# A change to a kernel

A Trainium2 kernel in raw Bass. Each change is traced through the code before it is run; then its result is given, and at the end why.

## The inputs

From the reference program:

~~~python
D_MODEL = 1024
BATCH = 1
SEQ = 1024
DEPTH = 1
DEC_BATCH = 8
DEC_SEQ = 8
PAST_LEN = 4096
PAGE_SIZE = 128
N_HEADS = 8
HEAD_DIM = 64
N_KV_HEADS = 2
GROUP = N_HEADS // N_KV_HEADS
ATTN_DIM = N_HEADS * HEAD_DIM
KV_DIM = N_KV_HEADS * HEAD_DIM
N_IDX_HEADS = 4
IDX_DIM = 64
TOPK_MAX = 256
CONV_DIM = D_MODEL - ATTN_DIM
CONV_WIDTH = 3
MIX_DIM = ATTN_DIM + CONV_DIM
D_FF = 2816
PLE_DIM = 256
ROPE_THETA = 10000.0
RMS_EPS = 1e-6
Q_BLOCK = 128
_SPLITS = (ATTN_DIM, KV_DIM, KV_DIM, N_IDX_HEADS * IDX_DIM, IDX_DIM, N_IDX_HEADS, CONV_DIM, CONV_DIM, CONV_DIM)
PROJ_DIM = ATTN_DIM + 2 * KV_DIM + N_IDX_HEADS * IDX_DIM + IDX_DIM + N_IDX_HEADS + 3 * CONV_DIM
kernel_name = 'hybrid_dsa_shortconv_macaron_step'
_drawn_inputs = setup_inputs
def setup_inputs(seed: int = 0) -> dict:
    key = jax.random.key(seed)
    ks = jax.random.split(key, 32)
    f32 = jnp.float32
    n_pages = PAST_LEN // PAGE_SIZE
    n_pool = (DEC_BATCH * n_pages * 5) // 4
    def nrm(k, shape, scale):
        return jax.random.normal(k, shape, f32) * scale
    def gain(k, shape):
        return 1.0 + 0.05 * jax.random.normal(k, shape, f32)
    page_table = jax.random.permutation(ks[0], n_pool)[:DEC_BATCH * n_pages].reshape(DEC_BATCH, n_pages).astype(jnp.int32)
    return {
        'x_prompt': nrm(ks[1], (BATCH, SEQ, D_MODEL), 1.0),
        'x_sample': nrm(ks[2], (DEC_BATCH, DEC_SEQ, D_MODEL), 1.0),
        'cache_k': nrm(ks[3], (DEPTH, n_pool, PAGE_SIZE, N_KV_HEADS, HEAD_DIM), 1.0),
        'cache_v': nrm(ks[4], (DEPTH, n_pool, PAGE_SIZE, N_KV_HEADS, HEAD_DIM), 1.0),
        'cache_idx_k': nrm(ks[5], (DEPTH, n_pool, PAGE_SIZE, IDX_DIM), 1.0),
        'state_conv': nrm(ks[6], (DEPTH, DEC_BATCH, CONV_WIDTH - 1, CONV_DIM), 1.0),
        'page_table': page_table,
        'p_prompt': nrm(ks[7], (DEPTH, BATCH, SEQ, PLE_DIM), 1.0),
        'p_sample': nrm(ks[8], (DEPTH, DEC_BATCH, DEC_SEQ, PLE_DIM), 1.0),
        'g_ffn1': gain(ks[9], (DEPTH, D_MODEL)),
        'w1_gate': nrm(ks[10], (DEPTH, D_MODEL, D_FF), D_MODEL ** -0.5),
        'w1_up': nrm(ks[11], (DEPTH, D_MODEL, D_FF), D_MODEL ** -0.5),
        'w1_down': nrm(ks[12], (DEPTH, D_FF, D_MODEL), D_FF ** -0.5),
        'g_mix': gain(ks[13], (DEPTH, D_MODEL)),
        'w_in': nrm(ks[14], (DEPTH, D_MODEL, PROJ_DIM), D_MODEL ** -0.5),
        'conv_w': nrm(ks[15], (DEPTH, CONV_WIDTH, CONV_DIM), CONV_WIDTH ** -0.5),
        'w_out': nrm(ks[16], (DEPTH, MIX_DIM, D_MODEL), MIX_DIM ** -0.5),
        'g_ffn2': gain(ks[17], (DEPTH, D_MODEL)),
        'w2_gate': nrm(ks[18], (DEPTH, D_MODEL, D_FF), D_MODEL ** -0.5),
        'w2_up': nrm(ks[19], (DEPTH, D_MODEL, D_FF), D_MODEL ** -0.5),
        'w2_down': nrm(ks[20], (DEPTH, D_FF, D_MODEL), D_FF ** -0.5),
        'g_ple': gain(ks[21], (DEPTH, D_MODEL)),
        'w_ple_gate': nrm(ks[22], (DEPTH, D_MODEL, D_MODEL), D_MODEL ** -0.5),
        'w_ple_proj': nrm(ks[23], (DEPTH, PLE_DIM, D_MODEL), PLE_DIM ** -0.5),
        'g_final': gain(ks[24], (D_MODEL,)),
    }
def setup_inputs(seed=0):
    import zlib
    import numpy as np
    out = dict(_drawn_inputs(seed))
    spreads = {}
    factors = {'g_ffn2': 3.735, 'g_ple': 7.362}
    for name, (base, spread) in spreads.items():
        noise = np.random.default_rng([zlib.crc32(name.encode()), seed]).standard_normal(out[name].shape)
        drawn = base * np.exp(spread * noise) if base else spread * noise
        out[name] = __import__('jax').numpy.asarray(drawn.astype(out[name].dtype))
    for name, factor in factors.items():
        out[name] = (out[name] * factor).astype(out[name].dtype)
    return out
~~~

## The kernel

This version passes the check below. Parts that the changes do not touch are left out, as marked.

~~~python
import numpy as np
import concourse.bass as bass
from concourse import mybir
from contextlib import ExitStack
f32, f32r, bf16, i32 = mybir.dt.float32, mybir.dt.float32r, mybir.dt.bfloat16, mybir.dt.int32
fp16 = mybir.dt.float16
ALU, ACT, AX = mybir.AluOpType, mybir.ActivationFunctionType, mybir.AxisListType
D, FF = 1024, 2816
SEQ, NB, DT = 1024, 8, 8
NS = NB * DT
T = SEQ + NS
KT, FT = D // 128, FF // 128
# ... lines 13 to 33 left out
K_RING, V_RING = 3, 8
# ... lines 35 to 54 left out
def conv_part(t):
    return divmod(t - T_CONV, 3)
def weave(main, groups, first=0, last=None):
    near = lambda i: any(e[0] == "d" for e in main[i + 1:i + 3])
    spots = [i for i, e in enumerate(main) if e[0] == "p" and not near(i)][first:last]
    at = {}
    for k, g in enumerate(groups):
        at.setdefault(spots[min(len(spots) - 1, k * len(spots) // max(len(groups), 1))], []).extend(g)
# ... lines 63 to 67 left out
class Plan:
# ... lines 69 to 125 left out
        out = []
        for m in rows:
            w = self.weight("ring", N_IN + N_OUT + m)
            for c in CHUNKS[g]:
                out += self.product("pg", w, c, m) + self.product("pj", None, c, m) + [("sq", 4, c, m)]
        return out
    def norm(self, k, c, apart=False):
        groups = [[("sums", k, c)], [("diag", k, c)], [("spread", k, c)] + [("scale", k, c, m) for m in range(4)], [("scale", k, c, m) for m in range(4, KT)]]
        return groups if apart else [e for g in groups for e in g]
    def prompt(self, blocks):
        units = [(b, r) for b in blocks for r in range(8)]
        groups = []
        for s in range(len(units) + 2):
            now, one, two = [units[i] if 0 <= i < len(units) else None for i in (s, s - 1, s - 2)]
            qk = [("qk", *now, i) for i in range(len(qk_pieces(now[0])))] if now else []
            tr = [("ptr", *one, i) for i in range(len(page_groups(one[0])))] if one else []
            pv = [("pv", *two)] if two else []
            if s == 0:
                groups += [[("qb", now[0])], [], []]
            elif now and now[1] == 4 and now[0] + 1 in blocks:
                groups.append([("qb", now[0] + 1)])
            for i in range(max(len(qk), len(tr), 1)):
                groups.append(qk[i:i + 1] + (pv if i == 0 else []) + tr[i:i + 1])
        return groups
    def samples(self):
        logits, slot, at = [], {}, {}
        for ch in range(16):
            for i in range(5 if ch % 4 == 3 else 4):
                slot["kq", ch, i] = len(logits)
                logits.append((ch, i))
        piece = lambda k: ("kq", *divmod(k, 4))
        put = lambda s, e: at.setdefault(s, []).append(e)
        for ch in range(16):
            n = 5 if ch % 4 == 3 else 4
            end = slot["kq", ch, n - 1]
# ... lines 161 to 168 stand in the diff
            put(end, (1, ("smax", ch)))
            put(end + 1 + n, (2, ("ov", ch)))
            if ch % 4 == 3:
                put(end + 2, (5, ("vw", ch // 4)))
                put(end + 3, (5, ("vf", ch // 4)))
                put(end + 1 + n, (2.5, ("vo", ch // 4)))
        for k in range(K_RING, 64):
            s = slot[piece(k - K_RING)]
# ... lines 177 to 183 stand in the diff
    def order(self):
        squares = lambda k, c: [[("sq", k, c, m)] for m in range(KT)]
        flat = lambda groups: [e for g in groups for e in g]
        scales = lambda k, c, ms: [("scale", k, c, m) for m in ms]
        second = flat(squares(0, 1))
        ev = [("begin",)] + flat(squares(0, 0)) + [("weights", 0), ("sums", 0, 0), ("diag", 0, 0)] + second[:4] + [("spread", 0, 0)]
        ev += scales(0, 0, range(4)) + second[4:] + scales(0, 0, range(4, KT)) + [("weights", 1)]
        first = self.two_chunks(0, range(FT))
        ev += first[:1] + [("sums", 0, 1), ("diag", 0, 1)] + first[1:2] + [("spread", 0, 1)] + scales(0, 1, range(KT))
        first = first[2:]
        first = weave(first, [[("ga", i)] for i in range(NB * PAGES // 2)], 1, 140)
        ev += weave(first, squares(0, 2) + [[("sums", 0, 2)]], 20, 120)
        ev += self.down(0, PAIRS - 1, 0, 1)
        last = self.down(0, PAIRS - 1, 1, 1)
        ev += last[:6] + [("sums", 1, 0), ("diag", 1, 0)] + last[6:] + [("spread", 1, 0)] + [("scale", 1, 0, m) for m in range(KT)]
        ev += [("spill", 0), ("rtab", 0), ("il", 0), ("il", 1)]
        first = weave(self.in_proj(0), self.norm(1, 1, True), 0, 2)
        side = [[("iw", 0)], [("prep",)]] + [[("isc", 2, h, 0), ("isc", 2, h + 1, 0)] for h in (0, 2)]
        side += [[("isc", 3, h, 0), ("isc", 3, h + 1, 0)] for h in (0, 2)] + [[("wm",)], [("sil", 0)]]
        for kc in range(9):
            g = ([("sil", kc + 1)] if kc < 8 else []) + [("siw", kc)] + ([("il", kc + 2)] if kc + 2 < 8 else [])
            side.append(g)
        side[-1].append(("diag", 0, 2))
        side += [[("spread", 0, 2)] + [("scale", 0, 2, m) for m in range(4)], [("scale", 0, 2, m) for m in range(4, KT)], [("vtr", 0)]]
        side += [[("st", j)] for j in range(10)]
        ev += weave(first, side, 13, None)
        first = self.one_chunk(0)
        search = [[("st", j)] for j in range(10, 32)] + [[("sties", i)] for i in range(7)]
        groups = self.samples()
        for i in range(K_RING):
            search[2 + 2 * i] += groups[i]
        search[10] += [("qs",)] + groups[K_RING]
        groups = groups[K_RING + 1:]
        for j in range(32):
            groups[2 + 2 * j].append(("bt", "A", j))
# ... lines 219 to 222 left out
        first = weave(first, groups + units + [[], [("mix", 0)], [("back", 0)]], 45, -2)
# ... lines 224 to 312 left out
    def n(self, kind, *key):
        return self.count[kind][key]
# ... lines 315 to 362 left out
def program(nc, t_in, t_out, x_spill, idx_flat):
# ... lines 364 to 368 left out
    with ctx:
        def at(name, shape, dt, offset):
            return nc.alloc_sbuf_tensor_at(name, shape, dt, offset=16512 + offset)
        def sem(name):
            return ctx.enter_context(nc.semaphore(name))
        XA, XNA, XB, XNB, H, P, FREE = 63488, 81920, 118784, 135168, 167936, 180736, 197120
# ... lines 375 to 389 left out
        mxr, nb, rs, ri = [small[:, 8 + 2 * j:10 + 2 * j] for j in range(4)]
        mx2, cnt, reached, room = small[:, 24:28].rearrange("p (a b) -> p a b", b=2), small[:, 28:36], small[:, 36:38], small[:, 38:40]
        s_reached, s_other, eps = small[:, 40:41], small[:, 41:42], small[:, 42:43]
        smx = small[:, 43:53].rearrange("p (a b) -> p a b", b=5)
        s_low, s_sum, s_inv = small[:, 53:54], small[:, 54:55], small[:, 55:56]
        s_nb, s_l = [small[:, o:o + 8].rearrange("p (a b) -> p a b", b=4) for o in (16, 56)]
        s_w, s_f = small[:, 28:32], small[:, 32:36]
        cand, drop = [small_i[:, 2 * j:2 * j + 2] for j in range(2)]
        s_cand, s_with_bit, s_drop = [small_i[:, 6 + j:7 + j] for j in range(3)]
        raw = [at(f"raw{s}", [128, KT, 128], f32, 38912 + 4096 * s) for s in range(2)]
        hi = {("w", s): at(f"w_hi{s}", [128, KT, 128], f32r, 6144 + 4096 * s) for s in range(RING)}
        lo = {("w", s): at(f"w_lo{s}", [128, KT, 128], f32r, 22528 + 4096 * s) for s in range(RING)}
        hi.update({("d", s): at(f"d_hi{s}", [128, KT, 128], f32r, 47104 + 4096 * s) for s in range(2)})
        lo.update({("d", s): at(f"d_lo{s}", [128, KT, 128], f32r, 55296 + 4096 * s) for s in range(2)})
        tb = [at(f"tb{i}", [128, WIDTH[0]], f32, 47104 + 2304 * i) for i in range(4)]
        rope = [at(f"rope{g}", [128, 2, WIDTH[g]], f32, 56320) for g in range(2)]
        x = [at("xa", [128, KT, WIDTH[0]], f32, XA), at("xb", [128, KT, WIDTH[1]], f32, XB)]
        attn = [at("attn_a", [128, 4, WIDTH[0]], f32, XA), at("attn_b", [128, 4, WIDTH[1]], f32, XB)]
        convf = [at("convf_a", [128, 4, WIDTH[0]], f32, XA + 9216), at("convf_b", [128, 4, WIDTH[1]], f32, XB + 8192)]
        xn_hi = [at("xna_hi", [128, KT, WIDTH[0]], f32r, XNA), at("xnb_hi", [128, KT, WIDTH[1]], f32r, XNB)]
        xn_lo = [at("xna_lo", [128, KT, WIDTH[0]], f32r, XNA + 18432), at("xnb_lo", [128, KT, WIDTH[1]], f32r, XNB + 16384)]
        xnf = [at("xna_f", [128, KT, WIDTH[0]], f32, XNA + 18432), at("xnb_f", [128, KT, WIDTH[1]], f32, XNB + 16384)]
        h_hi = [at("ha_hi", [128, 2, WIDTH[0]], f32r, H), at("hb_hi", [128, 2, WIDTH[1]], f32r, H)]
        h_lo = [at("ha_lo", [128, 2, WIDTH[0]], f32r, H + 4608), at("hb_lo", [128, 2, WIDTH[1]], f32r, H + 4096)]
        silu = [at("silu_a", [128, WIDTH[0]], f32, H + 9216), at("silu_b", [128, WIDTH[1]], f32, H + 8192)]
        sq = [at(f"sq{s}", [128, 512], f32, FREE + 2048 * s) for s in range(3)]
        ssq = [at("ssq_a", [128, WIDTH[0]], f32, FREE + 6144), at("ssq_b", [128, WIDTH[1]], f32, FREE + 8448)]
        diag_free, diag_h = at("diag", [128, 4, 128], f32, FREE + 10496), at("diag_h", [128, 4, 128], f32, 60928)
        sel_raw = at("sel_raw", [128, 2, 256], f32, FREE + 12544)
        iqT = [at("iqT_a", [128, 2, WIDTH[0]], f32, H), at("iqT_b", [128, 2, WIDTH[1]], f32, H + 3584)]
        vT = [at("vT_a", [128, WIDTH[0]], f32, H + 4608), at("vT_b", [128, WIDTH[1]], f32, H + 7680)]
        iwT = [at("iwT_a", [128, WIDTH[0]], f32, H + 4608), at("iwT_b", [128, WIDTH[1]], f32, H + 7680)]
        ikT = at("ikT", [128, SEQ], f32, P)
        kT_hi, kT_lo = at("kT_hi", [128, SEQ], f32r, P + 4096), at("kT_lo", [128, SEQ], f32r, P + 8192)
        V = at("V", [128, 8, 128], f32, P + 12288)
# ... lines 425 to 431 stand in the diff
                  4: at("score4", [128, 640], f32, FREE), 5: at("score5", [128, 768], f32, FREE + 2560),
                  6: at("score6", [128, 896], f32, FREE + 5632), 7: at("score7", [128, 1024], f32, FREE + 9216)}
        S0 = at("S0", [128, HW], f32, FREE)
        s_hits = at("s_hits", [128, HW], bf16, FREE + 8224)
        smask = at("smask", [128, HW], bf16, FREE + 8448)
        s_cands, s_drops, s_extra = at("s_cands", [128, 32], i32, FREE + 12352), at("s_drops", [128, 32], i32, FREE + 12480), at("s_extra", [128, 8], f32, FREE + 12608)
        b_cands, b_drops, b_extra = at("b_cands", [128, 32], i32, FREE + 15360), at("b_drops", [128, 32], i32, FREE + 15488), at("b_extra", [128, 8], f32, FREE + 15616)
        idxp = [at(f"idxp{s}", [128, 4, 512], f32, XNB + 8192 * s) for s in range(2)]
        R = [at(f"R{s}", [128, 2, 512], f32, XNB + 16384 + 4096 * s) for s in range(2)]
        iqbd = at("iqbd", [128, 4, 64], f32, XNB + 24576)
        WT = at("WT", [128, 2, 128], f32, XNB + 25600)
# ... lines 443 to 449 stand in the diff
        equal = [at("equal_a", [128, 512], bf16, XNA + 17152), at("equal_b", [128, 1024], bf16, FREE + 13312)]
        ties = [at("ties_a", [128, 512], fp16, XNA + 18176), at("ties_b", [128, 1024], fp16, XNB + 28928)]
        Sx = [[at(f"Sx_a{s}", [128, 512], f32, XNA + 2048 * s) for s in range(2)], [at(f"Sx_b{s}", [128, 1024], f32, XNB + 4096 * s) for s in range(2)]]
        PT = [[at(f"PT_a{s}", [128, 4, 128], f32, XNA + 4096 + 2048 * s) for s in range(2)],
              [at(f"PT_b{s}", [128, 8, 128], f32, XNB + 8192 + 4096 * s) for s in range(2)]]
        q_at = (XNA + 8192, XNB + 16384)
        qb_hi = [[at(f"qb_hi{g}{s}", [128, 4, 128], f32r, q_at[g] + 4096 * s) for s in range(2)] for g in range(2)]
        qb_lo = [[at(f"qb_lo{g}{s}", [128, 4, 128], f32r, q_at[g] + 4096 * s + 2048) for s in range(2)] for g in range(2)]
        inv = [at("inv_a", [128, 128], f32, XNA + 16384), at("inv_b", [128, 128], f32, XNB + 24576)]
        above = at("above", [128, HW], bf16, XNA + 6144)
        cum = at("cum", [128, HW], fp16, XNA + 10272)
        Sa = [at(f"Sa{s}", [128, 1024 + NS * s], f32, FREE + 4096 * s) for s in range(2)]
        qs_hi, qs_lo, qs_f = [at(name, [128, 4, 192], dt, XNA + o) for name, dt, o in (("qs_hi", f32r, 25088), ("qs_lo", f32r, 28160), ("qs_f", f32, 28160))]
        Oc = at("Oc", [128, 4, 128], f32, XNA + 31232)
        wide = at("wide", [128, 4, 128], f32, XNA + 33280)
        new_f = at("new_f", [128, NB, DT], f32, XNA + 35328)
        mask_new = at("mask_new", [128, NS], bf16, XNA + 35584)
        res = at("res", [128, 128], f32, XNA + 35712)
        diag_s = at("diag_s", [128, 4, 128], f32, XNA + 33280)
        pages = at("pages", [128, 4 * (V_RING + K_RING), 128], f32, XNA)
        k_tile, v_tile = (lambda n: 4 * (V_RING + n % K_RING)), (lambda n: 4 * (n % V_RING))
        slot_of = lambda tile: pages[:, tile:tile + 4, :].rearrange("p (b r) n -> p b (r n)", b=2)
        kv_k = [slot_of(k_tile(s)) for s in range(K_RING)]
        kv_kr = [at(f"kv_kr{s}", [128, 2, 256], f32r, XNA + 16384 + 2048 * s) for s in range(K_RING)]
        kv_v = [slot_of(v_tile(s)) for s in range(V_RING)]
        pe_hi = [[at(f"pe_hi{g}{kt}", [128, WIDTH[g]], f32r, P + (0, 9216)[g] + 4 * WIDTH[g] * kt) for kt in range(2)] for g in range(2)]
        pe_lo_at = ((P + 4608, P + 6912), (P + 13312, FREE + 12544))
        pe_lo = [[at(f"pe_lo{g}{kt}", [128, WIDTH[g]], f32r, pe_lo_at[g][kt]) for kt in range(2)] for g in range(2)]
        pe_raw = [[at(f"pe_raw{g}{kt}", [128, WIDTH[g]], f32, pe_lo_at[g][kt]) for kt in range(2)] for g in range(2)]
        ps = ctx.enter_context(nc.psum_tensor("ps", [128, 8, 512], f32))
        gain = lambda k, kt: consts[:, k * KT + kt:k * KT + kt + 1]
        tap = lambda j, w: consts[:, 40 + 3 * j + w:41 + 3 * j + w]
        causal8, own8 = consts[64:128, 52:60], consts[64:128, 60:68]
        bank = lambda pn, c: ps[:, pn % PROD, 0:CH[c][1]]
        own = lambda c: slice(CH[c][0], CH[c][0] + CH[c][1])
        h_at = lambda c, s: (slice(None), s, own(c))
        def sc(b):
            return scores[b][:, :]
        def hits_of(name, j):
            return hits if name != "B1" else early_hits if j < EARLY else late_hits
        memset_done, consts_loaded, rest_loaded, sel_ready = sem("memset_done"), sem("consts_loaded"), sem("rest_loaded"), sem("sel_ready")
        x_loaded = [[sem(f"x_loaded{c}{j}") for j in range(2)] for c in range(3)]
        loaded, hi_done, lo_done = [sem(f"loaded{s}") for s in range(2)], sem("hi_done"), sem("lo_done")
        prod_done, silu_done, hmul_done, hhi_done, h_ready = sem("prod_done"), sem("silu_done"), sem("hmul_done"), sem("hhi_done"), sem("h_ready")
        down_done, acc_done = sem("down_done"), sem("acc_done")
        sq_done, ssq_done, sums_done, rms_done, recip_done = sem("sq_done"), sem("ssq_done"), sem("sums_done"), sem("rms_done"), sem("recip_done")
        diag_done, spread_done, xnf_done, xn_hi_done = sem("diag_done"), sem("spread_done"), sem("xnf_done"), sem("xn_hi_done")
        xn_pool, xn_dve = sem("xn_pool"), sem("xn_dve")
        idx_gathered, idx_loaded = sem("idx_gathered"), [sem(f"idx_loaded{s}") for s in range(2)]
        x_spilled, rope_loaded = [sem(f"x_spilled{g}") for g in range(2)], [sem(f"rope_loaded{g}") for g in range(2)]
        in_act, in_dve, rope_mul, rope_done = sem("in_act"), sem("in_dve"), sem("rope_mul"), sem("rope_done")
        k_hi_done, k_ready, k_stored, stored = sem("k_hi_done"), sem("k_ready"), sem("k_stored"), sem("stored")
        conv_step, conv_summed, conv_done = sem("conv_step"), sem("conv_summed"), sem("conv_done")
        iw_t, iw_copied, prep_zero, prep_done, wm_t, wm_ready = sem("iw_t"), sem("iw_copied"), sem("prep_zero"), sem("prep_done"), sem("wm_t"), sem("wm_ready")
        idx_mm, idx_relu, idx_acc = sem("idx_mm"), sem("idx_relu"), sem("idx_acc")
        si_mm, si_relu, si_w, si_evac, s0_pad = sem("si_mm"), sem("si_relu"), sem("si_w"), sem("si_evac"), sem("s0_pad")
# ... lines 506 to 511 left out
        kv_loaded = [sem(f"kv_loaded{s}") for s in range(K_RING)]
        K_hi_done, K_ready, s_mm, s_evac, s_step, s_nbias, s_exp = sem("K_hi_done"), sem("K_ready"), sem("s_mm"), sem("s_evac"), sem("s_step"), sem("s_nbias"), sem("s_exp")
# ... lines 514 to 540 left out
        def _(sp):
# ... lines 542 to 612 left out
            def kv_load(k):
# ... lines 614 to 617 left out
                if k >= K_RING:
                    sp.wait_ge(s_mm, n("kq", *divmod(k - K_RING, 4)))
                if k >= V_RING:
                    sp.wait_ge(s_pv, n("vp", *divmod(k - V_RING, 4)))
                for b in range(2):
                    for r in range(2):
                        kt, vt, page = k_tile(k) + 2 * b + r, v_tile(k) + 2 * b + r, numbers[4 * (k % 4) + 2 * b + r]
                        dma(pages[:, vt:kt + 1:kt - vt, :], t_in["vk_pages"][bass.ds(page, 1)].rearrange("o p (a n) -> (o p) a n", a=2)).then_inc(kv_loaded[k % K_RING], 16)
# ... lines 626 to 641 left out
            does = {"begin": begin, "ld": next_load, "ga": gather, "il": index_keys, "spill": spill, "rtab": rope_table, "p": product,
                    "kl": kv_load, "back": back, "pe": embed, "y": result}
# ... lines 644 to 650 left out
        def _(pool):
            g_ = nc.gpsimd
            def begin():
                g_.memset(ones[:, :], 1.0)
                g_.memset(eps[:, :], 1e-6).then_inc(memset_done, 1)
                g_.memset(iqbd[:, :, :], 0.0).then_inc(prep_zero, 1)
            def split(l):
                slot, name = plan.items[l]
                pool.wait_ge(hi_done, l + 1)
                g_.tensor_tensor(lo[slot][:, :, :], raw[l % 2][:, :, :], hi[slot][:, :, :].bitcast(f32), ALU.subtract).then_inc(lo_done, 1)
            def scale(k, c, m):
                if k < 4 and m in POOL_LO:
                    g = GROUP[c]
                    pool.wait_ge(xn_hi_done, n("xn_hi", k, c, m))
                    g_.tensor_tensor(xn_lo[g][:, m, own(c)], xnf[g][:, m, own(c)], xn_hi[g][:, m, own(c)].bitcast(f32), ALU.subtract).then_inc(xn_pool, 1)
            def product(pn, half):
                kind, w, c, key = products[pn]
                if kind != "in" or half < PARTS[c] - 1 or key[0] != T_K:
                    return
                g, (o, k) = GROUP[c], CH[c]
                first, at_ = FIRST[c], PPOS[c]
                pool.wait_ge(k_hi_done, c + 1)
                z = tb[2]
                if c == 0:
                    g_.tensor_tensor(kn_lo[:, :], z[:, 0:NS], kn_hi[:, :].bitcast(f32), ALU.subtract)
                g_.tensor_tensor(kT_lo[:, at_:at_ + k - first], z[:, o + first:o + k], kT_hi[:, at_:at_ + k - first].bitcast(f32), ALU.subtract).then_inc(k_ready, 1)
            def pad(kc):
                if kc == 0:
                    pool.wait_ge(xnf_done, n("scale", 1, 1, KT - 1))
                    g_.memset(S0[0:64, HALF:HW], NEG).then_inc(s0_pad, 1)
            def queries(b):
                g = group(b)
                pool.wait_ge(q_hi_done, n("qb", b))
                g_.tensor_tensor(qb_lo[g][b % 2][:, :, :], attn[g][:, :, lcol(b):lcol(b) + 128], qb_hi[g][b % 2][:, :, :].bitcast(f32), ALU.subtract).then_inc(q_ready, 1)
            def sample_queries():
                pool.wait_ge(prod_done, last_in[0] + 1)
                pool.wait_ge(rope_done, n("rope", T_V - 1, 0))
                g_.memset(qs_f[:, :, :], 0.0).then_inc(qs_step, 1)
                pool.wait_ge(qs_step, 1)
                for gg in range(4):
                    for h in range(2):
                        for b in range(2):
                            src = attn[0][64 * h:64 * h + 64, gg, 0:NS].rearrange("p (q b t) -> p q b t", b=2, t=DT)
                            last = g_.tensor_copy(qs_f[64 * h:64 * h + 64, :, 128 * b + 32 * h + 8 * gg:128 * b + 32 * h + 8 * gg + 8], src[:, :, b, :])
                last.then_inc(qs_step, 1)
                pool.wait_ge(qs_step, 2)
                g_.tensor_copy(qs_hi[:, :, :], qs_f[:, :, :]).then_inc(qs_step, 1)
                pool.wait_ge(qs_step, 3)
                g_.tensor_tensor(qs_lo[:, :, :], qs_f[:, :, :], qs_hi[:, :, :].bitcast(f32), ALU.subtract).then_inc(qs_ready, 1)
            def keys(ch, i):
# ... lines 701 to 707 stand in the diff
                    g_.tensor_tensor(xn_lo[g][:, 4 + j, :], convf[g][:, j, :], xn_hi[g][:, 4 + j, :].bitcast(f32), ALU.subtract).then_inc(mixc_ready, 1)
            def embed(g):
                for kt in range(2):
                    pool.wait_ge(pe_hi_done, 2 * g + kt + 1)
                    last = g_.tensor_tensor(pe_lo[g][kt][:, :], pe_raw[g][kt][:, :], pe_hi[g][kt][:, :].bitcast(f32), ALU.subtract)
                last.then_inc(pe_ready, 1)
            does = {"begin": begin, "sp": split, "scale": scale, "p": product, "sil": pad, "qb": queries, "qs": sample_queries,
                    "ks": keys, "mix": mix, "pe": embed}
            for e in events:
                if e[0] in does:
                    does[e[0]](*e[1:])
        @block.scalar
        def _(act):
            A = nc.scalar.activation
            def begin():
                act.dma_start(x[0][:, 4:8, own(0)], t_in["x_in"][:, 4:8, 0:CH[0][1]]).then_inc(x_loaded[0][1], 16)
                act.dma_start(x[0][:, 4:8, own(1)], t_in["x_in"][:, 4:8, CH[1][0]:WIDTH[0]]).then_inc(x_loaded[1][1], 16)
                for dst, src in ((ptab[:, :], "page_table"), (conv_st[:, :, :, :], "conv_state"), (wgt[:, :, :], "wgt_sel"),
                                 (bits[:, :], "bits"), (sel_raw[:, :, :], "sel")):
                    act.dma_start(dst, t_in[src]).then_inc(rest_loaded, 16)
                for j in range(2):
                    act.dma_start(x[1][:, 4 * j:4 * j + 4, :], t_in["x_in"][:, 4 * j:4 * j + 4, BASE[1]:T]).then_inc(x_loaded[2][j], 16)
            def split(l):
                slot, name = plan.items[l]
                act.wait_ge(loaded[l % 2], 16 * (l // 2 + 1))
                if name[0] == "w":
                    if name[1] >= RING:
                        act.wait_ge(prod_done, plan.last_use[name[1] - RING] + 1)
                elif name[0] == "d":
                    f, g, pair = name[1:4]
                    if pair:
                        act.wait_ge(down_done, n("down", f, pair - 1, CHUNKS[g][-1], KT - 1))
                    elif (f, g) != (0, 0):
                        act.wait_ge(down_done, n("down", *((f, PAIRS - 1, 1) if g else (f - 1, PAIRS - 1, 2)), KT - 1))
                    if pair == 0 and (f, g) in ((0, 1), (1, 0)):
# ... lines 743 to 748 left out
                A(hi[slot][:, :, :], raw[l % 2][:, :, :], ACT.Copy).then_inc(hi_done, 1)
# ... lines 750 to 764 left out
            def sums(k, c):
                if (k, c) == (0, 2):
                    act.wait_ge(rest_loaded, 80)
                    A(sel[:, :, :].rearrange("p (a b) m -> p a (b m)", a=2), sel_raw[:, :, :], ACT.Copy).then_inc(sel_ready, 1)
# ... lines 769 to 772 left out
            def scale(k, c, m):
                if k < 4:
                    g = GROUP[c]
                    act.wait_ge(xnf_done, n("scale", k, c, m))
                    A(xn_hi[g][:, m, own(c)], xnf[g][:, m, own(c)], ACT.Copy).then_inc(xn_hi_done, 1)
            def product(pn, half):
# ... lines 779 to 789 left out
                elif kind == "up":
# ... lines 791 to 793 left out
                    A(h_hi[g][h_at(c, j % 2)], z, ACT.Copy).then_inc(hhi_done, 1)
# ... lines 795 to 802 left out
            def projected(pn, t, c, g, z):
                o, k = CH[c]
                if t < T_V:
# ... lines 806 to 809 left out
                    if t == T_IK:
                        for q in range(2):
                            A(zt[64 * q:64 * q + 64, own(c)], z[0:64], ACT.Copy)
                        A(iwT[g][64:96, own(c)], z[64:96], ACT.Copy)
                    for q in range(4):
                        src = (32 * (q ^ 1)) % (64 if t == T_IK else 128)
                        last = A(swp[32 * q:32 * q + 32, own(c)], z[src:src + 32], ACT.Copy)
                    last.then_inc(in_act, 1)
                    if t == T_K:
                        first, at_ = FIRST[c], PPOS[c]
                        act.wait_ge(rope_done, n("rope", t, c))
                        if c == 0:
                            A(kn_hi[:, :], tb[2][:, 0:NS], ACT.Copy)
                        A(kT_hi[:, at_:at_ + k - first], tb[2][:, o + first:o + k], ACT.Copy).then_inc(k_hi_done, 1)
                elif t == T_V:
                    act.wait_ge(prod_done, pn + 1)
                    act.wait_ge(iw_copied, g + 1)
                    A(vT[g][:, own(c)], z, ACT.Copy).then_inc(in_act, 1)
                elif conv_part(t)[1] == 0:
# ... lines 829 to 833 left out
                    A(tb[0][:, own(c)], z, ACT.Copy).then_inc(in_act, 1)
# ... lines 835 to 847 left out
            def sample_scores(kc):
# ... lines 849 to 852 left out
                A(S0[64 * half:64 * half + 64, o:o + k], ps[64 * half:64 * half + 64, 7, 0:k], ACT.Copy).then_inc(si_evac, 1)
# ... lines 854 to 860 left out
                    act.wait_ge(b_cand_ready, q)
                    A(hits_of(name, j)[b][:, :], sc(b), ACT.Sign, bias=b_cands[:, j:j + 1].bitcast(f32), scale=-1.0,
                      accum_out=b_extra[:, 0:1]).then_inc(b_signs_added, 1)
            def values(g):
                act.wait_ge(v_t, g + 1)
                A(V[:, 4 * g:4 * g + 4, :].rearrange("p a b -> p (a b)"), ps[:, 5, :], ACT.Copy).then_inc(v_copied, 1)
                if g == 0:
                    A(vn[:, :], ps[0:NS, 7, 0:128], ACT.Copy).then_inc(v_copied, 1)
            def queries(b):
                g = group(b)
                if b == 0:
                    act.wait_ge(s_pv, total("vp"))
                act.wait_ge(prod_done, last_in[g] + 1)
                act.wait_ge(rope_done, n("rope", T_V - 1, CHUNKS[g][-1]))
                if b - 2 in BLOCKS[g]:
                    act.wait_ge(qk_done, n("qk", b - 2, 7, len(qk_pieces(b - 2)) - 1))
                A(qb_hi[g][b % 2][:, :, :], attn[g][:, :, lcol(b):lcol(b) + 128], ACT.Copy).then_inc(q_hi_done, 1)
            def logits(b, r, i):
                if i + 1 < len(qk_pieces(b)):
                    return
                g, s = group(b), r % 2
                u, k = n("pv", b, r), 128 * (b + 1)
                act.wait_ge(nb_done, u)
                A(Sx[g][s][:, 0:k], Sx[g][s][:, 0:k], ACT.Exp, bias=nb[:, s:s + 1], scale=0.125, accum_out=rs[:, s:s + 1]).then_inc(exp_done, 1)
            def transposed(b, r, i):
                g = group(b)
                o, k = page_groups(b)[i]
                if i == 0:
                    u = n("pv", b, r)
                    act.wait_ge(ri_done, u)
                    wait(act, pv_done, u - 2)
                    A(dg[:, r % 2, :], ident[:, 0, :], ACT.Copy, scale=ri[:, r % 2:r % 2 + 1]).then_inc(dg_done, 1)
                act.wait_ge(tr_done, n("ptr", b, r, i))
                wait(act, pv_done, n("pv", b, r) - 2)
                A(PT[g][r % 2][:, o:o + k, :].rearrange("p a b -> p (a b)"), ps[:, 6, 0:128 * k], ACT.Copy).then_inc(pt_done, 1)
            def keys(ch, i):
# ... lines 897 to 905 stand in the diff
                act.wait_ge(s_nbias, ch + 1)
                A(Sa[ch % 2][:, 0:m], Sa[ch % 2][:, 0:m], ACT.Exp, bias=s_nb[:, p % 2, cc:cc + 1], scale=0.125, accum_out=s_l[:, p % 2, cc:cc + 1]).then_inc(s_exp, 1)
            def sample_transposed(ch, i):
                k = n("vt", ch, i)
                act.wait_ge(s_tr, k)
                wait(act, s_pv, k - 2)
                s = (k - 1) % 2
                if i < 4:
                    A(PTs[s][:, :, :].rearrange("p a b -> p (a b)"), ps[:, 6, 256 * s:256 * s + 256], ACT.Copy).then_inc(s_pt, 1)
                else:
                    A(PTs[s][0:NS, 0, :], ps[0:NS, 6, 256 * s:256 * s + 128], ACT.Copy).then_inc(s_pt, 1)
            def shares(p):
                act.wait_ge(s_lowest, p + 1)
                A(s_w[:, :], s_nb[:, p % 2, :], ACT.Exp, bias=s_low[:, :], scale=-1.0).then_inc(s_weight, 1)
            def mix(g):
                act.wait_ge(conv_done, n("conv", 3, CHUNKS[g][-1]))
                act.wait_ge(o_done, n("o", BLOCKS[g][-1], 7))
                if g == 0:
                    act.wait_ge(s_o, 4)
                for j in range(4):
                    A(xn_hi[g][:, j, :], attn[g][:, j, :], ACT.Copy).then_inc(mix_hi, 1)
                    A(xn_hi[g][:, 4 + j, :], convf[g][:, j, :], ACT.Copy).then_inc(mix_hi, 1)
            def embed(g):
                act.wait_ge(pe_loaded[g], 32)
                for kt in range(2):
                    A(pe_hi[g][kt][:, :], pe_raw[g][kt][:, :], ACT.Copy).then_inc(pe_hi_done, 1)
            does = {"begin": begin, "sp": split, "sq": square, "sums": sums, "scale": scale, "p": product, "isc": index_logits, "st": sample_signs, "bt": signs,
                    "sil": sample_logits, "siw": sample_scores, "vtr": values, "qb": queries, "qk": logits, "ptr": transposed,
                    "ks": keys, "smax": weights, "vt": sample_transposed, "vw": shares, "mix": mix, "pe": embed}
            for e in events:
                if e[0] in does:
                    does[e[0]](*e[1:])
        @block.vector
        def _(dve):
            v = nc.vector
            steps = {}
# ... lines 942 to 967 left out
            def scale(k, c, m):
# ... lines 969 to 972 left out
                if k < 4 and m in DVE_LO:
                    kt = DVE_LO[m]
                    dve.wait_ge(xn_hi_done, n("xn_hi", k, c, kt))
                    v.tensor_tensor(xn_lo[g][:, kt, own(c)], xnf[g][:, kt, own(c)], xn_hi[g][:, kt, own(c)].bitcast(f32), ALU.subtract).then_inc(xn_dve, 1)
            def product(pn, half):
# ... lines 978 to 981 left out
                if kind == "up":
# ... lines 983 to 988 left out
                    v.tensor_tensor(h_lo[g][h_at(c, j % 2)], z, h_hi[g][h_at(c, j % 2)].bitcast(f32), ALU.subtract).then_inc(h_ready, 1)
# ... lines 990 to 1128 left out
            def threshold_bit(name, j):
# ... lines 1130 to 1134 left out
                count(hits, SEARCH[name], cand[:, :].bitcast(f32), ALU.is_ge)
# ... lines 1136 to 1186 left out
            def places_left(name):
                count(late_hits if name == "B1" else hits, SEARCH[name], cand[:, :].bitcast(f32), ALU.is_gt)
# ... lines 1189 to 1322 left out
            def sample_logits(ch, i):
                q = n("kq", ch, i)
                h = 256 * ((q - 1) % 2)
                k = 256 if i < 4 else NS
                dve.wait_ge(s_mm, q)
# ... lines 1328 to 1330 left out
            def sample_max(ch):
                p, cc = divmod(ch, 4)
                i = 4 if cc == 3 else 3
                dve.wait_ge(s_evac, n("kq", ch, i))
# ... lines 1335 to 1351 left out
            def sample_out(p):
# ... lines 1353 to 1356 left out
                step(v.tensor_reduce(res[:, :], wide[:, :, :].rearrange("p a b -> p b a"), axis=AX.X, op=ALU.add), s_step)
                for b2 in range(2):
                    for h in range(2):
                        rows, cols, tok = slice(64 * h, 64 * h + 64), 64 * b2 + 32 * h, 16 * p + 8 * b2
                        last = v.tensor_copy(attn[0][rows, :, tok:tok + 8], res[rows, cols:cols + 32].rearrange("p (g t) -> p g t", t=DT))
                last.then_inc(s_o, 1)
            def mix(g):
                for j in range(4):
                    dve.wait_ge(mix_hi, 8 * g + 2 * j + 1)
                    v.tensor_tensor(xn_lo[g][:, j, :], attn[g][:, j, :], xn_hi[g][:, j, :].bitcast(f32), ALU.subtract).then_inc(mixa_ready, 1)
            does = {"begin": begin, "sq": square, "sums": sums, "diag": diagonals, "scale": scale, "p": product, "d": add,
                    "iw": head_weights, "prep": prepare, "wm": head_matrix, "isc": index_scores, "bt": threshold_bit,
                    "exact": exact_level, "room": places_left, "ties": number_ties, "pick": choose, "st": sample_bit, "sties": sample_choice, "qk": logits, "ptr": inverse,
                    "pv": attended, "kq": sample_logits, "smax": sample_max, "ov": sample_part, "vw": sample_lowest, "vf": sample_shares, "vo": sample_out, "mix": mix}
# ... lines 1371 to 1374 left out
        def _(pe):
# ... lines 1376 to 1480 left out
            def head_weights(g):
                pe.wait_ge(in_act, n("in_act", in_at[T_IK, CHUNKS[g][-1]]))
                pe.wait_ge(consts_loaded, 32)
                if g:
                    pe.wait_ge(s_evac, total("kq"))
# ... lines 1486 to 1539 left out
            def logits(b, r, i):
                g, (rows, tile) = group(b), q_rows(r)
                o, k = qk_pieces(b)[i]
                if r == 0 and i == 0:
# ... lines 1544 to 1546 left out
                    if b == 0:
                        pe.wait_ge(s_evac, total("kq"))
# ... lines 1549 to 1555 left out
                    if b == 0:
                        pe.wait_ge(s_o, 4)
                    else:
                        pe.wait_ge(xnf_done, n("scale", 2, 1, KT - 1))
                pe.wait_ge(exp_done, n("pv", b, r))
                wait(pe, pt_done, q - 1)
                for j in range(k):
                    last = transpose(ps[:, 6, 128 * j:128 * j + 128], Sx[g][r % 2][:, 128 * (o + j):128 * (o + j) + 128], ident[:, 0, :])
                last.then_inc(tr_done, 1)
            def attend(b, r):
                g, (rows, tile) = group(b), q_rows(r)
                if r == 0 and b == 0:
                    pe.wait_ge(si_evac, 9)
                if r == 0 and b == 4:
                    pe.wait_ge(rms_done, n("sums", 2, 1))
                pe.wait_ge(pt_done, n("ptr", b, r, len(page_groups(b)) - 1))
                if r % 2 == 0:
                    wait(pe, o_done, n("o", b, r + 1) - 1)
                c0 = 256 * (tile % 2)
                for j in range(b + 1):
                    mm(ps[rows, 7, c0:c0 + 128], V[:, j, rows], PT[g][r % 2][:, j, :], start=j == 0, stop=j == b)
                pe.wait_ge(dg_done, n("dg", b, r))
                mm(ps[rows, 7, c0 + 128:c0 + 256], ones[:, 0:64], dg[:, r % 2, :], start=True, stop=True).then_inc(pv_done, 1)
            def sample_qk(ch, i):
                (p, cc), q = divmod(ch, 4), n("kq", ch, i)
                h = 256 * ((q - 1) % 2)
                if q == 1:
                    pe.wait_ge(qs_ready, 1)
                    pe.wait_ge(smask_ready, 1)
                    pe.wait_ge(sel_ready, 1)
                    pe.wait_ge(v_copied, 2)
                wait(pe, s_evac, q - 1)
                k = 256 if i < 4 else NS
                out = ps[:, 5, h:h + k]
                for b in range(2):
# ... lines 1591 to 1597 stand in the diff
                half = cc // 2 if i < 4 else 1
                rows = slice(64 * half, 64 * half + 64)
                o = 1024 * (cc % 2) + 256 * i
                mask = smask[rows, o:o + 256] if i < 4 else mask_new[rows, :]
                mm(out, sel[rows, 2 * p:2 * p + 2, :], mask, start=False, stop=True).then_inc(s_mm, 1)
            def sample_transposes(ch, i):
                k = n("vt", ch, i)
                pe.wait_ge(s_exp, ch + 1)
                wait(pe, s_pt, k - 1)
                wait(pe, s_wide, total_spreads[0])
                s = (k - 1) % 2
                if i < 4:
                    for j in range(2):
                        last = transpose(ps[:, 6, 256 * s + 128 * j:256 * s + 128 * j + 128], Sa[ch % 2][:, 256 * i + 128 * j:256 * i + 128 * j + 128], ident[:, 0, :])
                else:
                    last = transpose(ps[0:NS, 6, 256 * s:256 * s + 128], Sa[ch % 2][:, 1024:1024 + NS], ident[:, 0, :])
                last.then_inc(s_tr, 1)
            def sample_values(ch, i):
                k = n("vp", ch, i)
                s = (k - 1) % 2
                end = 4 if ch % 4 == 3 else 3
                pe.wait_ge(s_pt, k)
                if i == 0:
                    wait(pe, s_ov, ch)
                    if ch == 0:
                        pe.wait_ge(si_evac, 9)
                if i == 4:
                    mm(ps[:, 7, 0:128], vn[:, :], PTs[s][0:NS, 0, :], start=False, stop=True, skip_group_check=True).then_inc(s_pv, 1)
                    return
                for j in range(2):
                    for b in range(2):
                        last = mm(ps[:, 7, 64 * b:64 * b + 64], kv_v[(4 * ch + i) % V_RING][:, b, 128 * j:128 * j + 128], PTs[s][:, j, 64 * b:64 * b + 64],
                                  start=i == 0 and j == 0 and b == 0, stop=i == end and j == 1 and b == 1, skip_group_check=True)
                last.then_inc(s_pv, 1)
            total_spreads = [0]
# ... lines 1633 to 1641 left out
            does = {"begin": begin, "p": product, "d": down, "sums": sums, "spread": spread, "iw": head_weights, "wm": head_matrix,
                    "isc": index_logits, "sil": sample_logits, "siw": sample_scores, "vtr": values, "qk": logits, "ptr": transposes,
                    "pv": attend, "kq": sample_qk, "vt": sample_transposes, "vp": sample_values, "vo": sample_spread}
# ... lines 1645 to 1647 left out
def kernel(**inputs):
# ... lines 1649 to 1709 left out
    res = run_bass_kernel_spmd(nc, [{"in_" + k: a for k, a in arrays.items()}], core_ids=[0]).results[0]
    y = res["out_y"].transpose(2, 1, 0).reshape(T, D)
    k, v, ik = (res["out_" + n].T for n in ("k", "v", "ik"))
    conv = res["out_conv"]
# ... lines 1714 to 1718 left out
~~~

## The check

Each version is built for the chip and then run in the instruction-level simulator with its race detector on. The run must end, and the outputs must be finite and agree with the reference within bounds. A version can fail by a data race, a semaphore race, a deadlock, NaN or inf, wrong values, a read of memory that it has not written, or a refusal by the build. The simulator fills memory that was never written with NaN and refuses most reads of bytes that still belong to an earlier tile.

## Change 1, to the kernel above

~~~diff
--- before.py
+++ after.py
@@ -161,8 +161,8 @@
             for i in range(n):
                 s = slot["kq", ch, i]
                 put(s, (0, ("kq", ch, i)))
-                if i < 4 and (ch, i) != (15, 3):
-                    put(s, (-1, ("ks", *divmod(4 * ch + i + 1, 4))))
+                if i < 4 and 4 * ch + i < 62:
+                    put(s, (4, ("ks", *divmod(4 * ch + i + 2, 4))))
                 put(end + 1 + i, (3, ("vt", ch, i)))
                 put(end + 2 + i, (1, ("vp", ch, i)))
                 slot["vp", ch, i] = end + 2 + i
@@ -177,7 +177,7 @@
             if k >= V_RING:
                 s = max(s, slot[("vp", *divmod(k - V_RING, 4))])
             put(s, (5, ("kl", k)))
-        groups = [[("kl", k)] for k in range(K_RING)] + [[("ks", 0, 0)]]
+        groups = [[("kl", k)] for k in range(K_RING)] + [[("ks", 0, 0), ("ks", 0, 1)]]
         for s in range(max(at) + 1):
             groups.append([e for rank, e in sorted(at.get(s, []), key=lambda a: a[0])])
         return groups
@@ -425,7 +425,7 @@
         vn = at("vn", [NS, 128], f32, P + 14336)
         kn_hi, kn_lo = at("kn_hi", [128, NS], f32r, P + 14848), at("kn_lo", [128, NS], f32r, P + 15104)
         ik_s = at("ik_s", [128, NS], f32, P + 15360)
-        K_hi = [at("K_hi0", [128, 2, 256], f32r, P + 2048), at("K_hi1", [128, 2, 256], f32r, P + 10240)]
+        K_hi = [at("K_hi0", [128, 2, 256], f32r, P + 2048), at("K_hi1", [128, 2, 256], f32r, P + 10240), at("K_hi2", [128, 2, 256], f32r, XNA + 22528)]
         PTs = [at(f"PTs{s}", [128, 2, 128], f32, P + 6144 + 1024 * s) for s in range(2)]
         scores = {0: at("score0", [128, 128], f32, FREE + 12640), 1: at("score1", [128, 256], f32, FREE + 13152),
                   2: at("score2", [128, 384], f32, FREE + 14176), 3: at("score3", [128, 512], f32, H + 10752),
@@ -443,7 +443,7 @@
         Wm = at("Wm", [128, 2, 64], f32, XNB + 26624)
         ikn = at("ikn", [128, 4, DT], f32, XNB + 27136)
         rl = [at("rl_a", [128, 2, 512], f32, XNB + 27264), at("rl_b", [128, 2, 448], f32, H)]
-        hits = {2: at("hits2", [128, 384], bf16, XNA + 22528), 3: at("hits3", [128, 512], bf16, XNA + 23296),
+        hits = {2: at("hits2", [128, 384], bf16, 4704), 3: at("hits3", [128, 512], bf16, 4704),
                 6: at("hits6", [128, 896], bf16, XNB + 25088), 7: at("hits7", [128, 1024], bf16, XNB + 26880)}
         early_hits = {4: at("hits4_early", [128, 640], bf16, H), 5: at("hits5_early", [128, 768], bf16, H + 1280)}
         late_hits = {4: at("hits4_late", [128, 640], bf16, XNB + 25088), 5: at("hits5_late", [128, 768], bf16, XNB + 26368)}
@@ -701,7 +701,7 @@
                 k = n("ks", ch, i)
                 s = (k - 1) % K_RING
                 pool.wait_ge(K_hi_done, k)
-                g_.tensor_tensor(kv_kr[s][:, :, :], kv_k[s], K_hi[(k - 1) % 2][:, :, :].bitcast(f32), ALU.subtract).then_inc(K_ready, 1)
+                g_.tensor_tensor(kv_kr[s][:, :, :], kv_k[s], K_hi[(k - 1) % K_RING][:, :, :].bitcast(f32), ALU.subtract).then_inc(K_ready, 1)
             def mix(g):
                 for j in range(4):
                     pool.wait_ge(mix_hi, 8 * g + 2 * j + 2)
@@ -897,9 +897,9 @@
                 k = n("ks", ch, i)
                 s = (k - 1) % K_RING
                 act.wait_ge(kv_loaded[s], 64 * ((k - 1) // K_RING + 1))
-                if k > 2:
-                    act.wait_ge(s_mm, n("kq", *divmod(k - 3, 4)))
-                A(K_hi[(k - 1) % 2][:, :, :], kv_k[s], ACT.Copy).then_inc(K_hi_done, 1)
+                if k > K_RING:
+                    act.wait_ge(s_mm, n("kq", *divmod(k - 1 - K_RING, 4)))
+                A(K_hi[(k - 1) % K_RING][:, :, :], kv_k[s], ACT.Copy).then_inc(K_hi_done, 1)
             def weights(ch):
                 p, cc = divmod(ch, 4)
                 m = 1024 + (NS if cc == 3 else 0)
@@ -1591,7 +1591,7 @@
                     if i < 4:
                         j = n("ks", ch, i)
                         pe.wait_ge(K_ready, j)
-                        k_hi, k_lo = K_hi[(j - 1) % 2][:, b, :], kv_kr[(j - 1) % K_RING][:, b, :]
+                        k_hi, k_lo = K_hi[(j - 1) % K_RING][:, b, :], kv_kr[(j - 1) % K_RING][:, b, :]
                     else:
                         k_hi, k_lo = kn_hi[:, :], kn_lo[:, :]
                     split_mm(out, qs_hi[:, p, 64 * b:64 * b + 128], qs_lo[:, p, 64 * b:64 * b + 128], k_hi, k_lo, b == 0, False)
~~~

### Trace

1. Hunks in order.
- `samples`: `ks` goes from rank -1, one piece ahead, to rank 4, two pieces ahead; guard is now `4 * ch + i < 62`.
- Opening group: gains `("ks", 0, 1)`.
- `K_hi`: a third buffer at `XNA + 22528`, [128, 2, 256] f32r.
- `hits[2]`, `hits[3]`: both go to offset 4704.
- Pool `keys`: `K_hi` index modulo `K_RING` (3).
- ACT `keys`: guard `k > K_RING`, wait on `kq` of piece `k - 1 - K_RING`, same modulus.
- PE `sample_qk`: same modulus.

2. Is every key piece split exactly once and in order? The opening group gives pieces 0 and 1. `kq` of piece 0 emits piece 2, and piece 30 = (7, 2) emits piece 32 = (8, 0). Piece 61 = (15, 1) emits 63, while 62 and 63 emit nothing. The fifth entry of chunks 3, 7, 11 and 15 has i = 4 and is barred. That is 2 + 62 = 64 events, so `n("ks")` is piece + 1. The count closes.

3. Do the three engines name the same buffer? For piece 2, k = 3: ACT writes `K_hi[2]`, Pool reads `K_hi[2]` after `K_hi_done` reaches 3, and PE reads `K_hi[2]` and `kv_kr[2]` after `K_ready` reaches 3. For piece 3, k = 4, all three use slot 0. All indices are `(k - 1) % 3`. Consistent.

4. Is `K_hi` reuse ordered? ACT at k = 4 waits `s_mm` for `kq` of piece 0; at k = 64 for piece 60. `s_mm` is raised by the closing mask matmul of that piece. The Trainium skill says matmuls complete in program order, so all earlier reads of the slot are done. Pool's read precedes `K_ready`, on which PE waited. For k = 1 to 3 the slots are fresh. Closed.

5. Can ACT wait too early for a load? `kl` of piece k is placed at max(slot of piece k-3, slot of `vp` of piece k-8), rank 5. Piece 8 has its base at slot 5, and `vp` (0, 0) sits at 3 + 2 + 0 = 5, so `kl` is at slot 5. `ks` of piece 8 is emitted at slot 6. Around the five-entry chunk, piece 20 has base slot 18 (piece 17) and `vp` (3, 0) at 16 + 2 = 18; its `ks` is at piece 18, slot 19. The load event precedes the split event.

6. Can the SP, PE and ACT waits close a cycle? `kl` of piece 20 waits `kq` of piece 17 (slot 18, rank 0) and `vp` (3, 0) (slot 18, rank 1), whose `vt` is at slot 17. All stand before rank 5 of slot 18. `ks` of piece 20 at slot 19 waits additionally on `kq` of piece 17. PE needs K of piece 20 at slot 21. Each of these waits points back in the one event order, so no cycle appears among them.

7. Can `kv_loaded` be met by other increments? Each piece gives four DMAs of 16, hence 64. Piece 3 shares semaphore 0 with piece 0, but its load waits on `s_mm` for piece 0, after ACT's own wait of 64. Then ACT waits 128. No mixed count.

8. Does `K_hi2` overlap a live tile? It spans 22528 to 24576 beyond XNA. `pages` has 44 tiles of 512 bytes, ending exactly at 22528; `kv_kr` ends there too. `qs_hi` starts at 25088. `cum` lies lower. The old `hits` tiles were at 22528 to 24320 and have moved. Later tenants, `mix` writing `xn_lo[0]`, wait on `s_o` at 4, after all sample work.

9. Is the earlier tenant `xna_lo` (XNA + 18432 to 36864) finished before the first `K_hi2` write? Piece 2's split waits `kv_loaded[2]`, and that DMA itself lands in 20480 to 22528, inside the same `xna_lo`. The guard on the first loads is in left-out lines 614 to 617. A guard that clears PE's reads for this load covers rows read by the same last projection. In addition, slot 0's `ks` is queued after `kq` work only by event order, which is not a completion claim; the load is the ordering edge.

10. Does moving piece 1 forward clobber P + 10240? `K_hi1` occupies 10240 to 12288, the upper half of `kT_lo` (8192 to 12288). Group 0 contributes 512 prompt positions, filling 8192 to 10240. The upper half belongs to group 1's later projection. `K_hi0` sits likewise in the upper half of `ikT`. Its load event is at `search[4]` and its split at `search[10]`, so it is loaded first.

11. Do `hits2` and `hits3` at 4704 break search A? They span 4704 to 5472 and 4704 to 5728, below `w_hi0` at 6144. What else lies below 6144 is declared in left-out lines 375 to 389, so freedom of the gap is not shown.

12. Could ACT write one of them while DVE writes the other? `signs` uses `b_cands` (FREE + 15360) and `b_extra` (FREE + 15616). `score2` covers FREE + 14176 to 15712, and so holds both while search A needs that score. An ACT count during A would therefore destroy `score2` in the passing version, so A is counted by DVE alone. The cross-engine race closes.

13. Are the shared bytes read back, or written twice on DVE without order? `count(hits, SEARCH[name], ...)` writes one output per block. The body of `count`, of `number_ties` and of `choose` is left out. If `choose` used the `is_gt` masks of `places_left`, block 2's mask would be gone. If hits are only discarded outputs beside a sum, nothing is lost. Two DVE outputs into the same bytes come from one in-order queue; the Trainium skill calls that queue strict FIFO but warns that its drain is no visibility fence for read-after-write. Pool's `qs_f` memset followed by a wait before its copy shows the author guarding one same-engine overwrite, which leaves some risk here.

14. Are operands legal? `K_hi2` is f32r in SBUF written by ACT Copy, as are its siblings; offset 22528 and 4704 are multiples of 4. The Pool subtraction touches SBUF only.

15. Weighing. The key pipeline closes: counts, buffer indices, reuse waits and event order all agree. The riskiest new access is the ACT write of `K_hi[2]`, ordered by `act.wait_ge(kv_loaded[s], ...)` and `act.wait_ge(s_mm, n("kq", *divmod(k - 1 - K_RING, 4)))`. The residual doubt is the shared `hits` range: a same-engine overwrite race first, a lost mask second. No printed line shows either, so the forecast is a pass.

Verdict before the run: it passes the check (chance of passing: 62 in 100).

### Result

The version failed with a data race.

~~~text
RaceCondition: Single-core race (core 0)
WRITE(hits3_156) without proper synchronization with prior op WRITE(hits2_155) which is DVE instruction #798, but this WRITE is only synchronized with DVE instructions through #797.
Prior Instruction I-11411 : DVE TensorScalarPtr out=[dt.bfloat16@hits2_155_set:[[384, 128], [1, 384]], dt.float32@small_61_set+36:[[64, 128], [1, 1]]] in=[dt.float32@score2_130_set:[[384, 128], [1, 384]], dt.float32@small_i_62_set:[[9, 128], [1, 1]]] op0=AluOpType.is_ge reverse0=False op1=AluOpType.add reverse1=False apply_transpose=False is_tensor_scalar_addr=False is_scalar_tensor_tensor=False is_tensor_tensor_scan=False negate_second_output=False 
Current Instruction I-11412 : DVE TensorScalarPtr out=[dt.bfloat16@hits3_156_set:[[512, 128], [1, 512]], dt.float32@small_61_set+37:[[64, 128], [1, 1]]] in=[dt.float32@score3_131_set:[[512, 128], [1, 512]], dt.float32@small_i_62_set+1:[[9, 128], [1, 1]]] op0=AluOpType.is_ge reverse0=False op1=AluOpType.add reverse1=False apply_transpose=False is_tensor_scalar_addr=False is_scalar_tensor_tensor=False is_tensor_tensor_scan=False negate_second_output=False 
~~~

## Trying a fix

Steps 13 and 15 named this same-engine overwrite. DVE #798, I-11411, writes `hits2_155`; I-11412 writes `hits3_156`, synchronized only through #797, and both tiles start at 4704. The blocks need disjoint bytes, so `hits2` takes the 768 bytes after `ik_s`, up to `FREE`.

~~~diff
--- before.py
+++ after.py
@@ -444,5 +444,5 @@
         ikn = at("ikn", [128, 4, DT], f32, XNB + 27136)
         rl = [at("rl_a", [128, 2, 512], f32, XNB + 27264), at("rl_b", [128, 2, 448], f32, H)]
-        hits = {2: at("hits2", [128, 384], bf16, 4704), 3: at("hits3", [128, 512], bf16, 4704),
+        hits = {2: at("hits2", [128, 384], bf16, P + 15616), 3: at("hits3", [128, 512], bf16, 4704),
                 6: at("hits6", [128, 896], bf16, XNB + 25088), 7: at("hits7", [128, 1024], bf16, XNB + 26880)}
         early_hits = {4: at("hits4_early", [128, 640], bf16, H), 5: at("hits5_early", [128, 768], bf16, H + 1280)}
~~~

`hits2` now fills P + 15616 to 16384, clear of `ik_s` and `hits3`, so the two writes share nothing. `V` covers these bytes, but its upper half belongs to `values(1)`, which follows group 1's `iw_copied` and likely all of search A. The remaining risks are a left-out tenant in the P gap or above 4704, and a fault in the key pipeline that this race hid. Chance of passing: 80 in 100.

The patched version passed the check.

The run confirms that separate bytes for the two masks remove the overlapping write, and that no other fault showed behind it; the patched version was not run on a chip. It is a cure with no added wait, and every hunk of the key pipeline stays. The forecast's worry about a left-out tenant did not show. `hits2` now shares bytes with the upper half of `V`, so it relies on search A being over before `values(1)`; the lines that would order the two are left out here, and only the passing run speaks for it.

## Why change 1 failed

The rule comes from the checker's message: queue order on DVE does not count as synchronization between two overlapping writes. Before the change the two masks lay side by side, from `XNA + 22528` and from `XNA + 23296`, so the pair needed no wait.

Harm on a chip is unclear: the Trainium skill calls the VectorE queue strict FIFO and measures a stale same-engine read after a write, but that measurement is not of two overlapping writes.

The trace in hindsight. Step 13 asked about the very pair and then set it aside: "Two DVE outputs into the same bytes come from one in-order queue", with the overwrite left as "some risk". That takes issue order for the order that the check demands. The printed code hints at the demand: `sample_queries` puts `pool.wait_ge(qs_step, 1)` between a memset and the copies that overwrite part of it on one engine.

Step 15's "No printed line shows either" is no ground for a pass: the diff prints the overlap, and only a possible wait lies in the left-out body of `count`. Step 15 also names the wrong access as the riskiest: the ACT write of `K_hi[2]` has printed waits, while the second write at 4704 has none in print.

Step 11's doubt about the gap below `w_hi0` did not turn into a fault: `hits3` stayed there in the patched version, which passed. Step 9 leaned on left-out lines for `xna_lo`; that hid no failure.

To carry over. When outputs are moved onto overlapping bytes, even scratch that nobody reads, check each pair of successive writers, even on one engine: this checker wants two overlapping DVE writes ordered by a wait or an explicit drain, and queue order does not count.
